# A change to a kernel

A Trainium2 kernel in raw Bass. Each change is traced through the code before it is run; then its result is given, and at the end why.

## The inputs

From the reference program:

~~~python
D_MODEL = 1024
BATCH = 1
SEQ = 256
DEPTH = 1
N_ATTN_HEADS = 8
SUB_HEAD_DIM = 64
V_HEAD_DIM = 2 * SUB_HEAD_DIM
ATTN_WIDTH = N_ATTN_HEADS * V_HEAD_DIM
ROPE_THETA = 10000.0
Q_BLOCK = 128
LAMBDA_BASE = 0.8
LAMBDA_AMP = 0.6
LAMBDA_RATE = 0.3
LRU_WIDTH = 1024
LRU_BLOCKS = 8
LRU_BLOCK_DIM = LRU_WIDTH // LRU_BLOCKS
CONV_WIDTH = 4
CONV_PAD_LEFT = (CONV_WIDTH - 1) // 2
CONV_PAD_RIGHT = CONV_WIDTH - 1 - CONV_PAD_LEFT
LRU_C = 8.0
N_DIRECTIONS = 2
N_GATED_BRANCHES = 2
PROJ_WIDTH = 3 * ATTN_WIDTH + 2 * LRU_WIDTH + N_GATED_BRANCHES * D_MODEL
SPLIT_POINTS = (ATTN_WIDTH, 2 * ATTN_WIDTH, 3 * ATTN_WIDTH,
                3 * ATTN_WIDTH + LRU_WIDTH, 3 * ATTN_WIDTH + 2 * LRU_WIDTH)
N_GROUPS = 4
EXPERTS_PER_GROUP = 4
N_EXPERTS = N_GROUPS * EXPERTS_PER_GROUP
TOP_K_IN_GROUP = 2
EXPERT_HIDDEN = 512
TOKEN_BLOCK = 128
RMS_EPS = 1e-6
DEPTH_2 = 2
HEAD_DIM = 64
N_HEADS = 4
BRANCH_WIDTH = N_HEADS * HEAD_DIM
N_BRANCHES = 4
MLA_Q_RANK = 192
MLA_V_DIM = 64
def setup_inputs(seed=0):
    out = dict(first_inputs(seed))
    for name, value in second_inputs(seed + 1).items():
        if name != "x":
            out[name + "_2"] = value
    return out
def setup_inputs(seed=0):
    import zlib
    import numpy as np
    out = dict(_drawn_inputs(seed))
    spreads = {}
    factors = {'q_norm_gain': 4.316,
     'k_norm_gain': 2.798,
     'lambda_k2': 5.161,
     'lru_ba': 8.0,
     'lru_bi': 5.261,
     'b_group_router': 4.428,
     'b_expert_router': 3.267,
     'mla_q_norm_2': 8.0,
     'mla_kv_norm_2': 8.0,
     'nsa_pos_2': 4.771,
     'nsa_b1_2': 8.0,
     'nsa_b2_2': 8.0,
     'b_merge_2': 8.0}
    for name, (base, spread) in spreads.items():
        noise = np.random.default_rng([zlib.crc32(name.encode()), seed]).standard_normal(out[name].shape)
        drawn = base * np.exp(spread * noise) if base else spread * noise
        out[name] = __import__('jax').numpy.asarray(drawn.astype(out[name].dtype))
    for name, factor in factors.items():
        out[name] = (out[name] * factor).astype(out[name].dtype)
    return out
~~~

## The kernel

This version passes the check below. Parts that the changes do not touch are left out, as marked.

~~~python
import math
from contextlib import ExitStack
import numpy as np
import concourse.bass as bass
from concourse import mybir
P = 128
SEQ = 256
NT = SEQ // P
D = 1024
NC = D // P
PROJ = 7168
HEADS = 8
SUB = 64
VD = 2 * SUB
# ... lines 15 to 22 left out
HD = 64
# ... lines 24 to 33 left out
DENSE, SPARSE, MEDIUM = 3, 12, 4
# ... lines 35 to 48 left out
    at, table = 0, {}
# ... lines 50 to 60 left out
    def __init__(self, eng, sem, base=0):
        self.eng, self.sem, self.base, self.n = eng, sem, base, 0
# ... lines 63 to 69 left out
def two_blocks(nc, w, out, dbg=None):
# ... lines 71 to 73 left out
    with ctx:
        def sb(name, shape, dt=f32):
            return ctx.enter_context(nc.sbuf_tensor(name, shape, dt))
        def sem(name):
            return ctx.enter_context(nc.semaphore(name))
        RAW_SLOTS, MORE_RAW, SPLIT_SLOTS = 4, (9, 10, 5, 6), 2
        raw = sb("weights_raw", [P, RAW_SLOTS, SLOT])
        whi = sb("weights_high", [P, SPLIT_SLOTS, SLOT], f32r)
        wlo = sb("weights_low", [P, SPLIT_SLOTS, SLOT], f32r)
        act_hi = sb("act_high", [P, NC, SEQ], f32r)
        act_lo = sb("act_low", [P, NC, SEQ], f32r)
        with nc.sbuf_tensor("mid_scratch", [P, 2 * SLOT], f32) as mid_scratch:
            pass
        mid_hi = sb("mid_high", [P, NC, SEQ], f32r)
        mid_lo = sb("mid_low", [P, NC, SEQ], f32r)
        x_tm = sb("x_tokens", [P, NT, D])
        par = sb("params", [P, N_PARAMS])
        tiny = sb("tiny", [P, 264])
        layer_par = sb("layer_params", [P, N_LAYER_PARAMS])
# ... lines 93 to 98 stand in the diff
            def over(name, n, dt=f32r):
                return overlay.enter_context(nc.sbuf_tensor(name, [P, n], dt))
            over("moe_scratch", 3 * SLOT, f32)
            whi_third, wlo_third = over("weights_high_third", SLOT), over("weights_low_third", SLOT)
            xn_hi, xn_lo = (over(name, SLOT)[:, :].rearrange("p (t n) -> p t n", t=NT) for name in ("xn_high", "xn_low"))
            picked = [[over(f"picked_{half}{b}", SLOT)[:, :].rearrange("p (c t) -> p c t", c=NC)
                       for half in ("high", "low")] for b in range(2)]
        with ExitStack() as overlay:
# ... lines 107 to 112 stand in the diff
        def fm(n):
            return slot(n).rearrange("p (c t) -> p c t", c=NC)
        def tm(n):
            return slot(n).rearrange("p (t n) -> p t n", t=NT)
        def prm(name, a=0, b=None):
            at, n = PARAMS[name]
            return par[:, at + a:at + (n if b is None else b)]
        def lpar(name, a=0, b=None):
            at, n = LAYER_PARAMS[name]
            return layer_par[:, at + a:at + (n if b is None else b)]
        def bank(b, n=1):
            return psum[:, b * 512:(b + n) * 512]
        ident = prm("ident")
# ... lines 126 to 134 left out
        tile_used = sem("tile_used")
# ... lines 136 to 141 left out
        x_rows = sem("x_rows_complete")
        out_rows = sem("first_rows_out")
# ... lines 144 to 146 left out
        src_ready = sem("turn_source")
# ... lines 148 to 208 left out
        ordered = sem("experts_ordered")
        one_hot = sem("one_hot")
        gathered = sem("gathered")
# ... lines 212 to 217 stand in the diff
        s_turn = sem("sparse_turned")
        s_hi = sem("sparse_hidden_high")
        s_lo = sem("sparse_hidden_low")
        s_out = sem("sparse_out")
# ... lines 222 to 226 left out
        def k_major(m, k0, c0, n=512):
            return m[k0:k0 + 512, c0:c0 + n].rearrange("(k p) n -> p k n", p=P)
# ... lines 229 to 236 left out
        T_LRUO = len(tiles)
# ... lines 238 to 243 left out
        T_MOE = len(tiles)
        tiles += [(None, 512)] * (6 * EXPERTS)
        T_LAYERS = len(tiles)
# ... lines 247 to 260 left out
        SMALL_AT, at = [], T_MOE + 32
# ... lines 262 to 277 left out
        def half_at(part, n):
            return slice(1024 * part, 1024 * part + 2 * n)
        def chunk_at(k, n):
            at = 1024 * (k // 2) + k % 2 * n
            return slice(at, at + n)
# ... lines 283 to 285 left out
        def halves_of(n, r=0):
            return 2 * n + r * 2
        def split_halves(n, r=0):
            return halves_of(n - sum(i < n for i in PLAIN), r)
        def load_tile(sp, i, r=0, source=None):
            before = i - RAW_SLOTS if r else max(earlier_in_slot(i), default=None)
            if before in PLAIN:
                sp.wait_ge(tile_used, halves_of(before + 1))
# ... lines 294 to 300 stand in the diff
        def high(act, i, r=0, parts=(0, 1)):
            n = tiles[i][1]
            raw_landed(act, i, r)
            for part in parts:
                cols = slice(2 * n * part, 2 * n * part + 2 * n)
                if i >= SPLIT_SLOTS:
                    act.wait_ge(tile_used, halves_of(before_in_ring(i), r) + part + 1)
                nc.scalar.activation(hi_tile(i)[:, half_at(part, n)], raw_tile(i, n)[:, cols], ACT.Copy)\
                    .then_inc(hi_ready, 1)
        def low(dve, i, r=0, parts=(0, 1)):
            n = tiles[i][1]
            for part in parts:
                cols = slice(2 * n * part, 2 * n * part + 2 * n)
                dve.wait_ge(hi_ready, split_halves(i, r) + part + 1)
                dve.tensor_tensor(lo_tile(i)[:, half_at(part, n)], raw_tile(i, n)[:, cols],
                                  hi_tile(i)[:, half_at(part, n)].bitcast(f32), ALU.subtract).then_inc(lo_ready, 1)
# ... lines 317 to 320 left out
        xn = tm(11)
# ... lines 322 to 324 left out
        def norm_act(act, k, t):
            nc.scalar.activation(tm(5)[:, t, :], x_tm[:, t, :], ACT.Square, accum_out=n_ss[:, t:t + 1])\
# ... lines 327 to 334 left out
        def norm_dve(dve, k, t):
            scale_dve(dve, k, t)
            dve.tensor_scalar(xn[:, t, :], x_tm[:, t, :], n_rs[:, t:t + 1], None, ALU.mult).then_inc(src_ready, 1)
        def rows_bank(c, t):
            return bank(4 + 2 * t + c // 4)[:, c % 4 * P:(c % 4 + 1) * P]
        def turn_rows_pe(pe, k, src, t):
            pe.wait_ge(src_ready, 2 * k + t + 1)
# ... lines 342 to 366 left out
        def turn_late_pe(pe, k, src, t):
            pe.wait_ge(src_ready, 2 * k + t + 1)
# ... lines 369 to 390 left out
        def passes(a_hi, a_lo, i):
            whole_hi, whole_lo = hi_tile(i), lo_tile(i)
            return ((a_hi, whole_hi), (a_hi, whole_lo), (a_lo, whole_hi))
# ... lines 394 to 396 left out
        def half_used(last, k):
            if k % 2:
                last.then_inc(tile_used, 1)
        def block_start(pe, g, rb=0):
            if g >= 2:
                pe.wait_ge(block_free[g % 2], g // 2 + rb)
        def token_tile(pe, i, g, h, a_hi, a_lo, r=0, rb=0, halves=2, k0=0, k1=4):
            n = tiles[i][1]
            if h == 0 and k0 == 0:
                block_start(pe, g, rb)
            for k in range(k0, k1):
                half_ready(pe, i, k, r)
                for t in range(NT):
                    for q, (a, b) in enumerate(passes(a_hi, a_lo, i)):
                        last = pe.matmul(pair(g)[:, t * 512:t * 512 + n], a[:, 4 * h + k, t * P:(t + 1) * P],
# ... lines 412 to 420 stand in the diff
                return pe.matmul(pair(g)[:, t * 512:t * 512 + n], a[:, c0 + 4 * h + k, t * P:(t + 1) * P],
                                 b[:, chunk_at(k, n)], start=(h == 0 and k == 0 and q == 0),
                                 stop=(h == halves - 1 and k == 3 and q == 2))
            if turn is None:
                for k in range(4):
                    if t == 0:
                        half_ready(pe, i, k, r)
                    for q in range(3):
                        last = one(k, q)
                    if t == NT - 1:
                        half_used(last, k)
                return last
            pe.wait_ge(turned_hi, 4 * turn + 2 * t + h + 1)
            for k in range(4):
                if t == 0:
                    half_ready(pe, i, k, r)
                for q in range(2):
                    one(k, q)
            pe.wait_ge(turned_lo, 4 * turn + 2 * t + h + 1)
            for k in range(4):
                last = one(k, 2)
                if t == NT - 1:
                    half_used(last, k)
            return last
        def first_feature_tile(pe, i, g, a_hi, a_lo, turn):
# ... lines 446 to 454 left out
            for k in range(4):
                if k % 2 == 0:
                    pe.wait_ge(turned_hi, 4 * turn + k // 2 + 1)
                half_ready(pe, i, k)
                some(k, (0, 1))
            for k in range(4):
                if k % 2 == 0:
                    pe.wait_ge(turned_lo, 4 * turn + k // 2 + 1)
# ... lines 463 to 465 left out
        def feature_tile(pe, i, g, h, a_hi, a_lo, r=0, rb=0, k0=0, k1=4):
# ... lines 467 to 502 left out
        def out_tiles(pe, i0, g0, a_hi, a_lo, merged_split, r=0, rb=0):
# ... lines 504 to 507 left out
            for t in range(NT):
                for j in range(2):
                    last = token_rows(pe, i0 + 2 + j, g0 + j, 1, t, a_hi, a_lo, r, rb)
                if t == 0:
                    last.then_inc(out_rows, 1)
        def add_rows(dve, t):
# ... lines 514 to 516 left out
            last.then_inc(x_rows, 1)
        def free_both(dve, count):
            dve.wait_ge(x_rows, count)
            for p in range(2):
                dve.nop().then_inc(block_free[p], 1)
        def first_pe(pe):
# ... lines 523 to 549 left out
            def fill(n):
                for _ in range(n):
# ... lines 552 to 554 left out
                    a_hi, a_lo = (act_hi, act_lo) if i < T_LRUO else (mid_hi, mid_lo)
# ... lines 556 to 569 left out
            def scores(g):
# ... lines 571 to 575 left out
                for hh in range(2):
                    for c in range(2):
                        rows = slice(c * SUB, (c + 1) * SUB)
# ... lines 579 to 620 left out
        def first_act(act):
# ... lines 622 to 634 left out
            def read_block(g):
                act.wait_ge(tile_used, halves_of(2 * g + 2))
# ... lines 637 to 771 left out
        def first_dve(dve):
# ... lines 773 to 941 left out
            def head_scale(t):
# ... lines 943 to 946 left out
                rows = o_tm[:, t, :].rearrange("p (m n) -> p m n", n=VD)
                dve.tensor_tensor(rows, rows, bc(rsq[:, sums], [P, 8, VD]), ALU.mult).then_inc(src_ready, 1)
# ... lines 949 to 991 left out
            dve.wait_ge(out_rows, 1)
            add_rows(dve, 0)
            dve.wait_ge(x_rows, 1)
            norm_dve(dve, 1, 0)
            lows(2)
            dve.wait_ge(tile_used, halves_of(T_OUT + 4))
# ... lines 998 to 1000 left out
        def gate_product(dve, g):
            dve.wait_ge(tile_used, halves_of(2 * g + 2))
# ... lines 1003 to 1034 left out
        place_rank = slot(1)[:, 64:64 + NT * EXPERTS].rearrange("p (t r) -> p t r", t=NT)
        second_rank = slot(1)[:, 96:96 + NT * EXPERTS].rearrange("p (t r) -> p t r", t=NT)
        along, across = slot(1)[:, 128:256], slot(1)[:, 256:257]
        tie_row, row_of = slot(1)[:, 257:273], slot(1)[:, 273:275]
# ... lines 1039 to 1044 stand in the diff
        one_hots = [m[:, 4:6, :] for m in (mid_hi, mid_lo)]
        y_stage = [tm(11)[:, b, :] for b in range(2)]
        def gate_at(i):
            return M0 + 6 if i == 0 else M0 + 4 + 6 * i if i < MEDIUM else SMALL_AT[i - MEDIUM]
# ... lines 1049 to 1057 left out
        def slots_of(i):
            return slice(i % 2 * P, i % 2 * P + P) if i < MEDIUM else slice(i % 4 * 64, i % 4 * 64 + 64)
        def members(q):
            return range(2 * q, 2 * q + 2) if q < 2 else range(4 * q - 4, 4 * q)
        DENSE_TILES = [(d, part, h) for d, part in ((1, "g"), (1, "u"), (1, "d"), (2, "g"), (2, "u"), (3, "g"), (3, "u"),
                                                    (2, "d"), (3, "d")) for h in range(2)]
        DENSE_AT = dict(zip(DENSE_TILES, [M0 + 28, M0 + 29, *AMID, *range(M0 + 92, M0 + 96)]))
        AMID_TILES = [[DENSE_TILES[2 + AMID.index(n)] for n in range(a + 4, a + 6 - j % 2)] for j, a in enumerate(SMALL_AT)]
        D_GATE, D_UP, D_DOWN = ([[M0 + 2 * z, M0 + 2 * z + 1]] + [[DENSE_AT[d, part, h] for h in range(2)]
                                                                  for d in range(1, DENSE + 1)]
# ... lines 1068 to 1072 left out
        def up_tile_by_rows(pe, i, g):
# ... lines 1074 to 1082 left out
            last.then_inc(tile_used, 2)
        def down_tile(pe, i, g, c0=0, halves=False, k0=0, k1=4):
# ... lines 1085 to 1103 left out
        def small_tile(pe, i, out, stationary, first, final):
# ... lines 1105 to 1111 left out
            last.then_inc(tile_used, 2)
# ... lines 1113 to 1116 left out
        def small_gate_up(pe, i):
            q = group_of(i)
            for m, (out, at) in enumerate(((SMALL_GATE, gate_at(i)), (SMALL_UP, up_at(i)))):
                for h in range(2):
                    if i % 4 == 0 and m == 0:
                        pe.wait_ge(picked_hi, 4 * q + 2 + 2 * h)
                    small_tile(pe, at + h, out, lambda k: picked_plain[q - 2][:, 4 * h + k, slots_of(i)], h == 0, h == 1)
        def turn_small(pe, i):
            pe.wait_ge(s_hid, i + 1)
            for c in range(2):
                last = pe.transpose(SMALL_TURNED[:, c * P:(c + 1) * P], hid_n[:, c * P:(c + 1) * P], ident)
            last.then_inc(s_turn, 1)
        def small_down(pe, i):
# ... lines 1130 to 1137 left out
            for k in range(4):
                at = P * (k % 2) + 64 * (k // 2)
                for n, tile in enumerate(tiles_n):
                    last = pe.matmul(small_out_bank(i)[64 * n:64 * n + 64, :], hidT_n[:, at:at + 64],
                                     raw_tile(tile)[:, 512 * k:512 * k + 512], start=(k == 0), stop=(k == 3),
                                     tile_position=(0, 64 * n), skip_group_check=True)
# ... lines 1144 to 1150 stand in the diff
            if n >= 10:
                pe.wait_ge(picked_hi, n - 1)
            elif n >= 2:
# ... lines 1154 to 1174 stand in the diff
            if q == 0:
                return pe.matmul(bank(7)[:, 128 + 40 * t:168 + 40 * t], act_hi[:, k, cols], router_w[:, k, :, :],
                                 start=(n == 0), stop=False, skip_group_check=True)
            return pe.matmul(bank(7)[:, 128 + 40 * t:148 + 40 * t], act_lo[:, k, cols], router_w[:, k, 0, :],
                             start=False, stop=(k == NC - 1), skip_group_check=True)
        def first_routed_tile(pe, i, g, turn):
            block_start(pe, g)
            def some(k, s, q, start=False):
                a, b = passes(act_hi, act_lo, i)[q]
                return pe.matmul(pair(g)[:, s * SEQ:(s + 1) * SEQ], b[:, k * 512 + s * P:k * 512 + (s + 1) * P],
                                 a[:, k, :], start=start, stop=False, skip_group_check=True)
            for k in range(4):
                if k % 2 == 0:
                    pe.wait_ge(turned_hi, 4 * turn + k // 2 + 1)
# ... lines 1189 to 1193 left out
            pe.wait_ge(turned_hi, 4 * turn + 4)
            pe.wait_ge(turned_lo, 4 * turn + 4)
# ... lines 1196 to 1236 left out
        def moe_pe(pe):
# ... lines 1238 to 1259 left out
            for i in range(MEDIUM):
                q, cols = group_of(i), slots_of(i)
                after = (1, None, 2, 3)[i]
# ... lines 1263 to 1269 left out
                if after:
                    gather_chunk(pe, after, 0)
# ... lines 1272 to 1276 left out
                if after:
                    gather_chunk(pe, after, 1)
                if i:
                    pe.wait_ge(s_hid, i)
                item_tile(pe, up_at(i), bank(1), 0, *picked[q % 2], cols, True, False)
                if after:
                    gather_chunk(pe, after, 2)
# ... lines 1284 to 1289 stand in the diff
            pe.wait_ge(s_hid, MEDIUM)
            dense_tile(1, "g", 0)
            turn_hidden(pe, MEDIUM - 1)
            dense_tile(1, "g", 1)
# ... lines 1294 to 1303 left out
            for h in range(2):
                dense_tile(DENSE - 1, "d", h)
            pe.wait_ge(hid_lo, DENSE + 2)
            for t in range(NT):
                for n in range(2):
                    last = token_rows(pe, D_DOWN[DENSE][n], DB_DOWN[DENSE] + n, 0, t, mid_hi, mid_lo, halves=1,
                                      c0=hidden_at(DENSE))
                if t == 0:
                    last.then_inc(out_rows, 1)
        def dense_silu(act, d):
            g = DB_GATE[d]
            act.wait_ge(tile_used, halves_of(D_GATE[d][1] + 1))
# ... lines 1316 to 1320 left out
        def dense_high(act, d):
            g = DB_UP[d]
            act.wait_ge(block_free[g % 2], g // 2 + 1)
            c0 = hidden_at(d)
            nc.scalar.activation(mid_hi[:, c0:c0 + 4, :], hid.rearrange("p (k t) -> p k t", k=4), ACT.Copy)\
                .then_inc(hid_hi, 1)
        def first_hidden_high(act, half):
# ... lines 1328 to 1331 left out
            rows = slice(2 * half, 2 * half + 2)
            nc.scalar.activation(mid_hi[:, rows, :], hid.rearrange("p (k t) -> p k t", k=4)[:, rows, :], ACT.Copy)\
                .then_inc(hid_hi, 1)
        def pick_high(act, n):
            q, c = n // 4, n % 4
            to = picked[q][0] if q < 2 else picked_plain[q - 2]
            act.wait_ge(gathered, n + 1)
# ... lines 1339 to 1342 left out
        def item_silu(act, i):
            act.wait_ge(tile_used, halves_of(gate_at(i) + 2))
# ... lines 1345 to 1347 left out
        def item_high(act, i):
            act.wait_ge(s_turn, i + 1)
            if i:
                act.wait_ge(tile_used, halves_of(down_at(i - 1) + 2))
            nc.scalar.activation(mid_hi[:, 0:4, 0:P], bank(4).rearrange("p (k t) -> p k t", k=4), ACT.Copy)\
# ... lines 1353 to 1358 stand in the diff
        def small_silu(act, i):
            act.wait_ge(tile_used, halves_of(gate_at(i) + 2))
            act.wait_ge(s_hid, i)
            nc.scalar.activation(silu_n, SMALL_GATE, ACT.Silu).then_inc(s_silu, 1)
        def small_turned(act, i):
            act.wait_ge(s_turn, i + 1)
            if i > MEDIUM:
                act.wait_ge(tile_used, halves_of(down_at(i - 1) + 2))
            nc.scalar.activation(hidT_n, SMALL_TURNED, ACT.Copy).then_inc(s_hi, 1)
        def small_out(act, i):
            act.wait_ge(tile_used, halves_of(down_at(i) + 2))
            act.wait_ge(scattered[i % 2], 16 * (i // 2))
            nc.scalar.activation(y_stage[i % 2][:, 0:512], small_out_bank(i), ACT.Copy).then_inc(s_out, 2)
        def moe_act(act):
            roots_ready(act)
            for t in range(NT):
                act.wait_ge(x_rows, 1 + t)
# ... lines 1376 to 1381 left out
            turn_act(act, 2, act_hi, G2)
            high(act, M0 + 2)
            act.wait_ge(src_ready, 6)
            nc.scalar.activation(xn_hi, xn, ACT.Copy).then_inc(xn_split, 1)
# ... lines 1386 to 1404 left out
            for i in range(MEDIUM):
                after = (1, None, 2, 3)[i]
# ... lines 1407 to 1438 left out
        def dense_hidden(dve, d):
            g, g_gate = DB_UP[d], DB_GATE[d]
            dve.wait_ge(tile_used, halves_of(D_UP[d][1] + 1))
# ... lines 1442 to 1446 left out
            c0 = hidden_at(d)
            dve.tensor_tensor(mid_lo[:, c0:c0 + 4, :], hid.rearrange("p (k t) -> p k t", k=4),
                              mid_hi[:, c0:c0 + 4, :].bitcast(f32), ALU.subtract).then_inc(hid_lo, 1)
        def first_hidden(dve, half):
            g, cols = DB_UP[0], slice(512 * half, 512 * half + 512)
            if half:
                dve.wait_ge(tile_used, halves_of(D_UP[0][1] + 1))
# ... lines 1454 to 1458 left out
        def first_hidden_low(dve, half):
            dve.wait_ge(hid_hi, half + 1)
            rows = slice(2 * half, 2 * half + 2)
            dve.tensor_tensor(mid_lo[:, rows, :], hid.rearrange("p (k t) -> p k t", k=4)[:, rows, :],
                              mid_hi[:, rows, :].bitcast(f32), ALU.subtract).then_inc(hid_lo, 1)
        def dense_add(dve, d, n, before):
            g = DB_DOWN[d] + n
            dve.wait_ge(tile_used, halves_of(D_DOWN[d][n] + 1))
# ... lines 1467 to 1583 left out
        def pick_tokens(dve, q):
            if q >= 2:
                dve.wait_ge(place_mm, q - 1)
            for t in range(NT):
                for i in members(q):
                    cols = slots_of(i)
                    last = dve.tensor_scalar(one_hots[q % 2][:, t, cols], along[:, 0:cols.stop - cols.start],
                                             place_rank[:, t, DENSE + i:DENSE + i + 1], None, ALU.is_equal)
            last.then_inc(one_hot, 1)
# ... lines 1593 to 1600 left out
        def pair_places(dve, own, q):
            these = members(q)
            k = len(these)
            sums, at = scratch(2 * k), scratch(k)
            dve.wait_ge(place_mm, q + 1)
            own.done(dve.tensor_copy(sums, bank(7)[:, 64 + 2 * these[0]:64 + 2 * these[0] + 2 * k]))
            own.wait()
            two = sums.rearrange("p (j z) -> p j z", z=2)
            own.done(dve.scalar_tensor_tensor(at, two[:, :, 1], -4.0 * SEQ, two[:, :, 0], ALU.mult, ALU.add))
            own.wait()
            to = place_i[:, these[0]:these[0] + k]
# ... lines 1612 to 1617 stand in the diff
            dve.wait_ge(s_silu, i + 1)
            dve.wait_ge(s_turn, i)
            dve.tensor_tensor(hid_n, SMALL_UP, silu_n, ALU.mult).then_inc(s_hid, 1)
        def item_hidden(dve, i):
            dve.wait_ge(tile_used, halves_of(up_at(i) + 2))
# ... lines 1623 to 1630 left out
        def add_pairs(dve, own, t):
            dve.wait_ge(rows_in[t], 16)
            for z in range(2):
                own.done(dve.scalar_tensor_tensor(x_tm[:, t, :], pair_rows[:, t, z, :], w_top[z][:, t:t + 1],
                                                  x_tm[:, t, :], ALU.mult, ALU.add))
                own.wait()
        def moe_dve(dve, own):
            norm_dve(dve, 1, 1)
            low(dve, M0 + 1)
# ... lines 1640 to 1649 left out
            dve.tensor_tensor(xn_lo, xn, xn_hi.bitcast(f32), ALU.subtract).then_inc(xn_split, 1)
# ... lines 1651 to 1668 left out
            low(dve, M0 + 6)
# ... lines 1670 to 1672 left out
            low(dve, M0 + 7)
# ... lines 1674 to 1676 left out
            low(dve, M0 + 8)
# ... lines 1678 to 1680 left out
            pair_places(dve, own, 0)
            for i in range(MEDIUM):
                after = (1, None, 2, 3)[i]
                for n in range(6 if i else 4):
                    low(dve, gate_at(i) + n + 3)
                    if after and n < 4:
                        if after < 2:
                            pick_low(dve, 4 * after + n)
                    if n == 1 and i:
                        item_low(dve, i - 1)
                    if n == 2 and i in (1, 2):
# ... lines 1692 to 1699 stand in the diff
                beside, *more = AMID_TILES[i - MEDIUM]
                low(dve, DENSE_AT[beside])
                small_hidden(dve, i)
                for tile in more:
                    low(dve, DENSE_AT[tile])
                if i == SPARSE - 1:
                    low(dve, M0 + 92)
# ... lines 1707 to 1711 left out
            low(dve, M0 + 93)
            low(dve, M0 + 94)
            for h in range(2):
# ... lines 1715 to 1733 stand in the diff
        def moe_sp(sp):
            wg, wu, wd = (w[n][0] for n in ("w_expert_gate", "w_expert_up", "w_expert_down"))
            def gate_up(m, at, e):
                for h in range(2):
                    load_tile(sp, at + h, 0, (expert_source(m, e, 512 * h, 0), 512))
            def down(at, e):
                for h in range(2):
                    load_tile(sp, at + h, 0, (expert_source(wd, e, 0, 512 * h), 512))
            def dense_load(tile, e):
# ... lines 1743 to 1745 left out
                load_tile(sp, DENSE_AT[tile], 0, (source, 512))
            gate_up(wg, D_GATE[0][0], 0)
            gate_up(wu, D_UP[0][0], 0)
            down(D_DOWN[0][0], 0)
            sp.wait_ge(ordered, 1)
            def expert(r):
                return sp.value_load(order_i[0:1, r:r + 1], min_val=0, max_val=EXPERTS - 1)
            before = None
            for i in range(MEDIUM):
                e = expert(DENSE + i)
# ... lines 1756 to 1764 left out
            for i in range(MEDIUM, SPARSE):
                e = expert(DENSE + i)
# ... lines 1767 to 1782 left out
        def moe_pool(pool):
            pool.wait_ge(merged_ready, 2)
            pool.iota(along, [[1, P]], base=0, channel_multiplier=0, allow_small_or_imprecise_dtypes=True)
            pool.iota(across, [[0, 1]], base=0, channel_multiplier=1, allow_small_or_imprecise_dtypes=True)
            pool.iota(row_of, [[2 * P, NT]], base=0, channel_multiplier=2, allow_small_or_imprecise_dtypes=True)
            pool.iota(tie_row, [[-1, EXPERTS]], base=EXPERTS - 1, channel_multiplier=0,
# ... lines 1789 to 1796 stand in the diff
                    to, rows, n = pairs[:, :], y_stage[i % 2], 2 * SEQ
                else:
                    to, rows, n = pairs[:, :].rearrange("r (h n) -> (r h) n", h=2), y_stage[i % 2][:, 0:512], 4 * SEQ
                pool.indirect_dma_start(to, bass.IndirectOffsetOnAxis(ap=place_i[:, i:i + 1], axis=0), rows, None,
                                        bounds_check=n - 1, oob_is_err=False).then_inc(scattered[i % 2], 16)
# ... lines 1802 to 1806 left out
        L_TILES, L_BLOCKS = 40, 26
# ... lines 1808 to 1811 left out
        TB, BB = T_LAYERS, T_MOE // 2 + 16
# ... lines 1813 to 1816 left out
        KINDS = ["A", "D", "B", "cmp", "slc", "win"]
# ... lines 1818 to 1853 left out
        STACKED = ("A", "D")
# ... lines 1855 to 1865 left out
        def values_of(kind, kt, h):
# ... lines 1867 to 1870 left out
            at = {"A": AV + HD * h, "D": DV + HD * h, "slc": CVS, "win": CVW}[kind]
            return proj[:, kt, at:at + HD]
        def score_bank(kind, t):
            return pair(BB + D_SCORES) if (kind, t) == ("D", 1) else bank(4, 2)
        def layer_pe(pe, l):
            r, rb = l * L_TILES, l * (L_BLOCKS // 2)
            k = l * 2 + 3
# ... lines 1878 to 1884 stand in the diff
                pe.wait_ge(block_free[(BB + g) % 2], (BB + g) // 2 + 1 + rb)
            def filler(i, k0=0, k1=4):
                if i < W_GATE:
                    token_tile(pe, TB + i, BB + i // 2, i % 2, act_hi, act_lo, r, rb, k0=k0, k1=k1)
                else:
                    n = G.index(i)
                    feature_tile(pe, TB + i, BB + B_GATE + n // 2, n % 2, act_hi, act_lo, r, rb, k0, k1)
            def turn_heads(b, srcs, width):
                for h, src in enumerate(srcs):
                    for t in range(NT):
                        last = pe.transpose(bank(b)[0:width, h * SEQ + t * P:h * SEQ + (t + 1) * P], src(t), ident)
# ... lines 1896 to 1898 left out
            def prepare(kind):
                if kind in ("A", "D"):
# ... lines 1901 to 1952 left out
                elif kind == "cmp":
# ... lines 1954 to 1962 left out
                    for part in range(4):
# ... lines 1964 to 1973 left out
                        last.then_inc(tile_used, 1)
                    filler(G[9], 0, 2)
                    pe.wait_ge(prep_act, 11 + l * 13)
                    pe.transpose(bank(5)[:, 0:P], hid_tm, ident).then_inc(prep_pe, 1)
# ... lines 1978 to 1985 left out
            def scores(g):
# ... lines 1987 to 1989 left out
                if kind in STACKED:
                    for p in range(2):
                        for z in range(2):
                            rows, h = slice(z * HD, (z + 1) * HD), 2 * z + p
# ... lines 1994 to 2055 left out
            for half in range(2):
                for br in range(4):
# ... lines 2058 to 2071 left out
                    last.then_inc(tile_used, 1)
            out_tiles(pe, TB + W_OUT, BB + B_LOUT, act_hi, act_lo, lambda h: pe.wait_ge(mid_lo_ready, 2 * l + 4 + h), r, rb)
        def layer_act(act, l):
            own = Own(act, l_act_own, l * OWN_ACT)
            r, rb = l * L_TILES, l * (L_BLOCKS // 2)
# ... lines 2077 to 2079 left out
            def evict(g):
                n = tiles[TB + 2 * g][1]
                j = COLUMN_BLOCKS[g]
                act.wait_ge(tile_used, halves_of(TB + 2 * g + 2, r))
                src = pair(BB + g).rearrange("p (t n) -> p t n", t=NT)[:, :, 0:n]
                nc.scalar.activation(proj[:, :, 512 * j:512 * j + n], src, ACT.Copy)\
                    .then_inc(block_free[(BB + g) % 2], 1)
            def evicted(g):
                act.wait_ge(block_free[(BB + g) % 2], (BB + g) // 2 + 1 + rb)
# ... lines 2089 to 2091 left out
            def feed_gate(n):
                feed(gate_tile(n))
                if n % 2:
                    g = BB + B_GATE + n // 2
                    act.wait_ge(tile_used, halves_of(TB + gate_tile(n) + 1, r))
# ... lines 2097 to 2102 left out
            act.wait_ge(x_rows, 3 + 2 * l)
# ... lines 2104 to 2108 left out
            act.wait_ge(x_rows, 4 + 2 * l)
# ... lines 2110 to 2138 left out
            def prepare(kind):
# ... lines 2140 to 2171 left out
                elif kind == "cmp":
# ... lines 2173 to 2179 left out
                    act.wait_ge(tile_used, halves_of(TB + W_CMP + 2, r))
# ... lines 2181 to 2274 left out
            def merged_high(half):
                act.wait_ge(merged_ready, 2 * l + 3 + half)
                cs4 = slice(4 * half, 4 * half + 4)
                nc.scalar.activation(act_hi[:, cs4, :], fm(0)[:, cs4, :], ACT.Copy, scale=0.5).then_inc(mid_hi_ready, 1)
# ... lines 2279 to 2289 left out
        def layer_dve(dve, l):
            own = Own(dve, l_dve_own, l * OWN_DVE)
            r, rb = l * L_TILES, l * (L_BLOCKS // 2)
# ... lines 2293 to 2396 left out
            def arguments(g, kind, t, steps=(0, 1)):
# ... lines 2398 to 2403 left out
                if kind == "D":
# ... lines 2405 to 2418 left out
                    if t:
                        dve.nop().then_inc(block_free[(BB + D_SCORES) % 2], 1)
# ... lines 2421 to 2552 left out
            dve.nop().then_inc(src_ready, 2)
            turn_dve(dve, k + 1, mid_hi, mid_lo, HALF, (2, 3))
            for half in range(2):
                g = BB + B_BRANCH - 2 + half
                dve.wait_ge(block_free[g % 2], g // 2 + 1 + rb)
# ... lines 2558 to 2562 left out
            def add_parts(half):
                g = BB + B_BRANCH + 4 * half + 3
                m = merged_part(half, 0)
                dve.wait_ge(block_free[g % 2], g // 2 + 1 + rb)
# ... lines 2567 to 2570 left out
            for half in range(2):
                for br in range(4):
                    g = BB + B_BRANCH + 4 * half + br
                    gate = gates[:, 2048 * br + 1024 * half:2048 * br + 1024 * half + 1024]
                    dve.wait_ge(tile_used, halves_of(TB + branch_tile(half, br), r) + br % 2 + 1)
# ... lines 2576 to 2589 left out
            dve.wait_ge(out_rows, 3 + l)
            add_rows(dve, 0)
            dve.wait_ge(x_rows, 5 + 2 * l)
# ... lines 2593 to 2597 left out
            dve.wait_ge(tile_used, halves_of(TB + W_OUT + 4, r))
# ... lines 2599 to 2607 left out
        def layer_pool(pool, l):
            rb = l * (L_BLOCKS // 2)
            for half in range(2):
                for br in (1, 2):
                    g = BB + B_BRANCH + 4 * half + br
                    pool.wait_ge(block_free[g % 2], g // 2 + 1 + rb)
                pool.tensor_tensor(merged_part(half, 1), merged_part(half, 1), merged_part(half, 2), ALU.add)\
                    .then_inc(branch_added, 1)
        def layer_sp(sp, l):
# ... lines 2617 to 2634 left out
            for half in range(2):
                for br in (0, 2):
                    rows = one("w_branch_2")[:, br:br + 2, :, 512 * half:512 * half + 512]
# ... lines 2638 to 2642 left out
        def last_act(act):
            roots_ready(act)
            for t in range(NT):
                act.wait_ge(x_rows, 3 + 2 * LAYERS + t)
# ... lines 2647 to 2652 left out
        def last_sp(sp):
            for t in range(NT):
                sp.wait_ge(out_ready, t + 1)
                sp.dma_start(out[0][t * P:(t + 1) * P, :], xn[:, t, :]).then_inc(stored, 16)
            sp.wait_ge(stored, 16 * NT)
        @block.sync
        def _(sp):
            for t in range(NT):
                sp.dma_start(x_tm[:, t, :], w["x"][0][t * P:(t + 1) * P, :]).then_inc(x_in[t], 16)
# ... lines 2662 to 2668 left out
        def _(pool):
            pool.wait_ge(lo_ready, halves_of(2))
# ... lines 2671 to 2676 left out
            for l in range(LAYERS):
# ... lines 2678 to 2683 left out
                pool.dma_start(ukv, w["mla_w_ukv_2"][bass.ds(l, 1)].rearrange(flat)).then_inc(layer_in, 16)
# ... lines 2685 to 2741 left out
def pack(inputs):
    cols = lambda a: np.ascontiguousarray(np.asarray(a).reshape(-1, P).T)
    rows = lambda a: np.tile(np.asarray(a).reshape(1, -1), (P, 1))
# ... lines 2745 to 2764 left out
    return np.ascontiguousarray(np.concatenate(parts, axis=1), dtype=np.float32)
def pack_layer(i, l):
    cols = lambda a: np.ascontiguousarray(np.asarray(a).reshape(-1, P).T)
    rows = lambda a: np.tile(np.asarray(a).reshape(1, -1), (P, 1))
# ... lines 2769 to 2789 left out
    arrays.update(params=pack(inputs), masks=masks(), cmp_masks=cmp_masks(),
                  final_gain=np.tile(np.asarray(inputs["final_norm_g_2"]).reshape(1, -1), (P, 1)))
# ... lines 2792 to 2797 left out
~~~

## The check

Each version is built for the chip and then run in the instruction-level simulator with its race detector on. The run must end, and the outputs must be finite and agree with the reference within bounds. A version can fail by a data race, a semaphore race, a deadlock, NaN or inf, wrong values, a read of memory that it has not written, or a refusal by the build. The simulator fills memory that was never written with NaN and refuses most reads of bytes that still belong to an earlier tile.

## Change 1, to the kernel above

~~~diff
--- before.py
+++ after.py
@@ -93,6 +93,7 @@
         extra = sb("extra", [P, 240])
         order_i = sb("expert_order", [P, EXPERTS], mybir.dt.int32)
         place_i = sb("pair_places", [P, SPARSE], mybir.dt.int32)
+        fetch_i = sb("fetched_pairs", [P, 4], mybir.dt.int32)
         with nc.sbuf_tensor("arena", [P, 12 * SLOT], f32) as arena:
             pass
         with ExitStack() as overlay:
@@ -107,6 +108,7 @@
             over("moe_scratch_again", 7 * SLOT, f32)
             pair_rows = over("pair_rows", 2 * SLOT, f32)[:, :].rearrange("p (t z n) -> p t z n", t=NT, z=2)
         pairs = nc.dram_tensor("pairs", (2 * SEQ, D), f32, kind="Internal").ap()
+        pair_inputs = nc.dram_tensor("pair_inputs", (2 * SEQ, D), f32, kind="Internal").ap()
         psum = ctx.enter_context(nc.psum_tensor("psum", [P, 8 * 512], f32))
         def slot(n, k=1):
             return arena[:, n * SLOT:(n + k) * SLOT]
@@ -212,6 +214,9 @@
         picked_hi = sem("picked_high")
         picked_lo = sem("picked_low")
         place_mm = sem("place_products")
+        inputs_out = sem("pair_inputs_stored")
+        fetch_at = sem("fetch_places")
+        fetched = [sem(f"fetched{n}") for n in range(4)]
         placed = sem("places_ready")
         s_silu = sem("sparse_silu")
         s_hid = sem("sparse_hidden")
@@ -294,7 +299,7 @@
             elif before is not None:
                 sp.wait_ge(lo_ready, split_halves(before + 1, r))
             elif i >= RAW_SLOTS:
-                sp.wait_ge(place_mm, 4)
+                sp.wait_ge(gathered, 16)
             src, n = source or tiles[i]
             sp.dma_start(raw_tile(i, n).rearrange("p (k n) -> p k n", k=src.shape[1]), src)\
                 .then_inc(raw_ready[raw_slot(i)], 16)
@@ -412,9 +417,11 @@
                                          b[:, chunk_at(k, n)], start=(h == 0 and k == 0 and q == 0),
                                          stop=(h == halves - 1 and k == 3 and q == 2))
                 half_used(last, k)
-        def token_rows(pe, i, g, h, t, a_hi, a_lo, r=0, rb=0, halves=2, c0=0, turn=None):
+        def token_rows(pe, i, g, h, t, a_hi, a_lo, r=0, rb=0, halves=2, c0=0, turn=None, rows=None):
             n = tiles[i][1]
-            if h == 0 and t == 0:
+            if h == 0 and rows is not None:
+                pe.wait_ge(x_rows, rows + t)
+            elif h == 0 and t == 0:
                 block_start(pe, g, rb)
             def one(k, q):
                 a, b = passes(a_hi, a_lo, i)[q]
@@ -1039,6 +1046,7 @@
         half_row = slot(1)[:, 275:276]
         silu_n, hid_n, hidT_n = (slot(1)[:, a:a + 256] for a in (512, 768, 1024))
         picked_plain = [fm(7), fm(8)]
+        fetched_rows = [tm(5), tm(6)]
         below, ones = mid_hi[:, 6, 0:P], mid_hi[:, 6, P:2 * P]
         sel_r = mid_lo[:, 6, 0:NT * EXPERTS].rearrange("p (t e) -> p t e", t=NT)
         rows_r = mid_lo[:, 6, 32:32 + 2 * NT * EXPERTS].rearrange("p (t r z) -> p t r z", t=NT, z=2)
@@ -1144,7 +1152,7 @@
             last.then_inc(tile_used, 4)
         def gather_chunk(pe, q, c):
             n = 4 * q + c
-            if c == 0:
+            if q < 2 and c == 0:
                 pe.wait_ge(one_hot, q + 1)
             if n == 0:
                 pe.wait_ge(xn_split, 2)
@@ -1154,21 +1162,32 @@
                 pe.wait_ge(picked_lo, n - 1)
             for f in range(2):
                 fb = 2 * c + f
+                if q >= 2:
+                    for z in range(2):
+                        if n % 4 == 0 and f == 0:
+                            pe.wait_ge(fetched[2 * q - 4 + z], 16)
+                        last = pe.transpose(bank(5 + n % 2)[:, f * SEQ + z * P:f * SEQ + (z + 1) * P],
+                                            fetched_rows[q - 2][:, z, fb * P:(fb + 1) * P], ident)
+                    continue
                 for t in range(NT):
                     for z, part in enumerate((xn_hi, xn_lo)):
                         last = pe.matmul(bank(5 + n % 2)[:, f * SEQ:(f + 1) * SEQ], part[:, t, fb * P:(fb + 1) * P],
                                          one_hots[q % 2][:, t, :], start=(t == 0 and z == 0), stop=(t == 1 and z == 1))
             last.then_inc(gathered, 1)
-            if c == 3:
-                for i in members(q):
-                    n = slots_of(i).stop - slots_of(i).start
-                    for at in range(0, P, n):
-                        for t in range(NT):
-                            last = pe.matmul(bank(7)[at:at + n, 64 + 2 * i:66 + 2 * i],
-                                             one_hots[q % 2][:, t, slots_of(i)].bitcast(f32),
-                                             rows_r[:, t, DENSE + i, :].bitcast(f32), start=(t == 0), stop=(t == 1),
-                                             tile_position=(0, at))
-                last.then_inc(place_mm, 1)
+            if q < 2 and c == 3:
+                place_products(pe, q)
+        def place_products(pe, q):
+            if q >= 2:
+                pe.wait_ge(one_hot, q + 1)
+            for i in members(q):
+                n = slots_of(i).stop - slots_of(i).start
+                for at in range(0, P, n):
+                    for t in range(NT):
+                        last = pe.matmul(bank(7)[at:at + n, 64 + 2 * i:66 + 2 * i],
+                                         one_hots[q % 2][:, t, slots_of(i)].bitcast(f32),
+                                         rows_r[:, t, DENSE + i, :].bitcast(f32), start=(t == 0), stop=(t == 1),
+                                         tile_position=(0, at))
+            last.then_inc(place_mm, 1)
         def router_product(pe, n, q):
             t, k = n % 2, n // 2
             cols = slice(t * P, (t + 1) * P)
@@ -1284,6 +1303,8 @@
                 item_tile(pe, up_at(i) + 1, bank(1), 4, *picked[q % 2], cols, False, True)
                 if after:
                     gather_chunk(pe, after, 3)
+                if i in (1, 2):
+                    place_products(pe, i + 1)
                 if i:
                     item_down(pe, i - 1)
             pe.wait_ge(s_silu, MEDIUM)
@@ -1353,6 +1374,8 @@
                 .then_inc(s_hi, 1)
         def item_out(act, i, n):
             act.wait_ge(tile_used, halves_of(down_at(i) + n + 1))
+            if i == 0 and n == 0:
+                act.wait_ge(inputs_out, 64)
             if i >= 2 and n == 0:
                 act.wait_ge(scattered[i % 2], 16 * (i // 2))
             nc.scalar.activation(y_stage[i % 2][:, 512 * n:512 * n + 512], bank(2 + n), ACT.Copy).then_inc(s_out, 1)
@@ -1612,6 +1635,10 @@
             if q < 2:
                 dve.tensor_scalar(to, at, 4.0 * SEQ, None, ALU.add).then_inc(placed, 1)
             else:
+                for j in range(k):
+                    part, z = slice(64 * (j % 2), 64 * (j % 2) + 64), 2 * q - 4 + j // 2
+                    last = dve.tensor_scalar(fetch_i[part, z:z + 1], at[part, j:j + 1], 4.0 * SEQ, None, ALU.add)
+                last.then_inc(fetch_at, 1)
                 dve.tensor_scalar(to, at, 2.0, half_row, ALU.mult, ALU.add).then_inc(placed, 1)
         def small_hidden(dve, i):
             dve.wait_ge(tile_used, halves_of(up_at(i) + 2))
@@ -1692,8 +1719,10 @@
                         pick_tokens(dve, i + 1)
                     if n == 3:
                         item_hidden(dve, i)
-                        if after:
-                            pair_places(dve, own, after)
+                        if after == 1:
+                            pair_places(dve, own, 1)
+                    if n == 4 and i in (1, 2):
+                        pair_places(dve, own, i + 1)
             low(dve, M0 + 31)
             item_low(dve, MEDIUM - 1)
             for i in range(MEDIUM, SPARSE):
@@ -1715,19 +1744,19 @@
                 dense_add(dve, 2, h, DB_DOWN[2] if h else DB_DOWN[1] + 1)
             low(dve, M0 + 95)
             dve.wait_ge(block_free[(DB_DOWN[DENSE - 1] + 1) % 2], (DB_DOWN[DENSE - 1] + 1) // 2 + 1)
-            for t in range(NT):
-                add_pairs(dve, own, t)
-                if t:
-                    dve.wait_ge(tile_used, halves_of(D_DOWN[DENSE][1] + 1))
-                else:
-                    dve.wait_ge(out_rows, 2)
+            def last_sums(t):
                 for n in range(2):
                     o, xs = rows_out(n, t)
                     last = dve.scalar_tensor_tensor(xs, o, cs_rank[:, t, DENSE - 1:DENSE], xs, ALU.mult, ALU.add)
                 last.then_inc(x_rows, 1)
-                if t == 0:
-                    norm_dve(dve, 2, 0)
-                    low(dve, TB)
+            add_pairs(dve, own, 0)
+            dve.wait_ge(out_rows, 2)
+            last_sums(0)
+            add_pairs(dve, own, 1)
+            norm_dve(dve, 2, 0)
+            dve.wait_ge(tile_used, halves_of(D_DOWN[DENSE][1] + 1))
+            last_sums(1)
+            low(dve, TB)
             free_both(dve, 4)
         def expert_source(m, e, k0, c0):
             return m[bass.ds(e, 1)][:, k0:k0 + 512, c0:c0 + 512].rearrange("o (k p) n -> p (o k) n", p=P)
@@ -1789,8 +1818,21 @@
                       allow_small_or_imprecise_dtypes=True).then_inc(counting, 1)
             pool.wait_ge(counting, 1)
             pool.memset(tie_row[:, 0:1], -2.0 * EXPERTS * SEQ).then_inc(counting, 1)
+            pool.wait_ge(src_ready, 6)
+            for z in range(2):
+                for t in range(NT):
+                    pool.dma_start(pair_inputs[t * SEQ:(t + 1) * SEQ, :].rearrange("(p z) n -> p z n", z=2)[:, z, :], xn[:, t, :])\
+                        .then_inc(inputs_out, 16)
             pool.wait_ge(zeroed, 64)
             for i in range(SPARSE):
+                if i < 2:
+                    pool.wait_ge(inputs_out, 64)
+                    pool.wait_ge(gathered, 8)
+                    pool.wait_ge(fetch_at, i + 1)
+                    for z in range(2):
+                        pool.indirect_dma_start(fetched_rows[i][:, z, :], None, pair_inputs[:, :],
+                                                bass.IndirectOffsetOnAxis(ap=fetch_i[:, 2 * i + z:2 * i + z + 1], axis=0),
+                                                bounds_check=2 * SEQ - 1, oob_is_err=False).then_inc(fetched[2 * i + z], 16)
                 pool.wait_ge(s_out, 2 * i + 2)
                 pool.wait_ge(placed, group_of(i) + 1)
                 if i < MEDIUM:
@@ -1878,7 +1920,7 @@
             for t in range(NT):
                 turn_rows_pe(pe, k, xn, t)
                 for i in range(2):
-                    token_rows(pe, TB + i, BB, i, t, act_hi, act_lo, r, rb, turn=k)
+                    token_rows(pe, TB + i, BB, i, t, act_hi, act_lo, r, rb, turn=k, rows=3 + 2 * l)
             for i in range(2, EARLY_A):
                 token_tile(pe, TB + i, BB + i // 2, i % 2, act_hi, act_lo, r, rb)
             def evicted(g):
~~~

### Trace

1. Hunks in order.
   - `fetch_i` [P,4] int32 (16 bytes a partition); DRAM `pair_inputs` (512, 1024); semaphores `inputs_out`, `fetch_at`, four `fetched`.
   - `load_tile`: first use of an extra raw slot waits `gathered` 16 instead of `place_mm` 4.
   - `token_rows`: new `rows` argument waits `x_rows` in place of `block_start`.
   - `fetched_rows` = tm(5), tm(6).
   - `gather_chunk`: for q >= 2, transposes into banks 5/6; `place_products` split out, bank 7, called at i = 1, 2.
   - `item_out`: waits `inputs_out` 64 at i = 0.
   - `pair_places`: writes `fetch_i`; its calls move.
   - MoE tail reordered around `last_sums`.
   - Pool: four stores of `xn`, and indirect loads.
   - `layer_pe` passes `rows=3 + 2 * l`.

2. Space: 16 more bytes in SBUF and six more semaphores; the totals cannot be formed from the printed lines.

3. What owns slots 5 and 6? The overlay takes 3 slots of scratch, slots 3 and 4 for the third weights, then `xn_hi` and `xn_lo`: exactly slots 5 and 6. Their last printed readers are the q = 0, 1 products. Those are gather chunks 0..7, so `pool.wait_ge(gathered, 8)` covers them. PE matmuls finish in program order by the Trainium skill's tensor engine page, so the increment on the last one covers all.

4. Are fetched rows always written? An empty place gives `at` = 0 and index 1024, above 511, so that row is skipped. The bytes left are finite `xn_hi` or `xn_lo` values over the whole 2048-element slot, so no NaN. The matching output places are out of bounds in the scatter as well.

5. Do the indices match? `row_of` has multiplier 2 and step 256, so a place is 2·token + z. The stores put xn[p, t] at row 256t + 2p + z, for both z: the same row. For a present pair, `at` = place − 1024 and +1024 gives 0..511, exact in fp32.

6. `fetch_i` coverage. q = 2: j = 0, 1 write column 0 on partitions 0–63 and 64–127; j = 2, 3 write column 1. q = 3 writes columns 2 and 3. Products at 0 and 64 make `at` valid on both halves. Pool item 0 reads columns 0, 1 and item 1 reads 2, 3. Member j owns slots 64j.., which equal z·128 + 64(j%2): the transpose columns `f * SEQ + z * P` agree. The transpose is fp32 in, fp32 PSUM out, as `turn_small` does. `own.wait()` precedes the reads of `at`, and `fetch_at` sits on the last of four DVE writes in a FIFO engine.

7. `xn` against `y_stage`: both are tm(11). The stores wait `src_ready` 6, the value the Activation engine also takes before `xn_hi`. `item_out` at i = 0 waits `inputs_out` 64, the full count of four DMAs, before overwriting. Item 1 follows on that engine. Whether an omitted line reuses slot 11 in between is not visible.

8. Could the one-hot and bank 7 accesses collide? place_products(2) waits `one_hot` 3, raised by pick_tokens(2) at DVE i = 1, n = 2. That follows pair_places(1) at i = 0. place_products(3) waits `one_hot` 4, at i = 2, n = 2, after pair_places(2) at i = 1, n = 4. So no PE write overlaps the DVE copy. pick_tokens(2) overwrites `one_hots[0]` after `place_mm` 1, and pick_tokens(3) overwrites `one_hots[1]` after 2; both are after those gathers.

9. Does a cycle appear? DVE i = 1 takes lows M0+13..18. With three split slots low(M0+15) needs tile 12 used, the first up tile, which PE runs before place_products(2). That product needs only n = 2. Then item_down(0) uses tile 14, which frees low(M0+17) at n = 4, then pair_places(2) finds `place_mm` 3. Pool fetch 0 follows, and PE meets `fetched[0]`, `fetched[1]` only at i = 2.
   For q = 3: low(M0+21) needs tile 18, place_products(3) precedes item_down(1), and pair_places(3) runs at i = 2, n = 4. Pool first needs `s_out` 2, from item_out(0), which needs only tiles 14, 15 and the stores. PE meets `fetched[2]` at i = 3. Scatter 1 is later than before, but item_out(2) needs only `scattered[0]`. The omitted Activation order is not judged; no printed wait closes a loop.

10. `gathered` 16 for the extra slots (9, 10, 5, 6). It is raised by gather_chunk(3, 3), issued after item 3's `item_tile(pe, up_at(i) + 1, ...)`. So `picked[1]` in 9, 10 and both fetched tiles are already read. The place products no longer touch these slots.

11. Tail. `last_sums(0)` waits `out_rows` 2 and raises `x_rows` to 3. `norm_dve(2, 0)` then overwrites xn[:, 0], after rows_in of both t, while add_pairs(1) touches only x_tm[:, 1]. `last_sums(1)` keeps its `tile_used` wait on the final down tile, whose low M0+95 was already done. `low(dve, TB)` after it cannot be needed by that tile, so nothing is circular.

12. The dropped `block_start` for BB. At l = 0, t = 0 waits `x_rows` 3 and t = 1 waits 4. Down products put row t in `[t * 512]` of each pair, and `last_sums(t)` reads that bank before its increment. At l = 1 the values are 5 and 6, given by `add_rows`. The banks are safe.
   Question: can evict(0) raise `block_free` before `free_both`? evict(0) waits for tiles TB and TB+1. For l = 0 only low(TB) is printed before `free_both`, so TB+1's low comes after the nops. Even unordered, evicted(0) asks one more than the dropped wait did, so both increments are needed. Block BB+1 keeps its wait on the other parity. The later layers' lines around `free_both` are omitted.

13. Weighing: the riskiest new access is the indirect load into the slots of `xn_hi` and `xn_lo`, closed by `pool.wait_ge(gathered, 8)`; second is the dropped block wait, closed by `pe.wait_ge(x_rows, rows + t)`. No printed line yields a fault, so the forecast is a pass, with residual doubt over omitted users of slot 11 and semaphore ordering in later layers.

Verdict before the run: it passes the check (chance of passing: 78 in 100).

### Result

The version passed the check.

## Why change 1 passed

A near version failed with a data race:

~~~text
RaceCondition: Single-core race (core 0)
WRITE(arena) without proper synchronization with prior op READ(arena) that updates pair_inputs_stored to 48, but this WRITE only waited on pair_inputs_stored >= 0. The prior op is SDMA packets on SWDGE queue 0 (qPoolDynamic) engines 0,1,2,3,4,5,6,7,8,9,10,11,12,13,14,15 (#8 on engine 0).
Prior Instruction I-850 :  PL DMACopy out=[dt.float32@pair_inputs_set+1024:[[2048, 128], [1, 1024]]] in=[dt.float32@arena_set+22528:[[24576, 128], [1, 1024]]] queue=qPoolDynamic mode=Copy oob_is_err=True cce_op=AluOpType.bypass single_packet=False ant_dge_precooked=False  update:S[pair_inputs_stored]+=16
[cut]
~~~

From that version to this one:

~~~diff
--- before.py
+++ after.py
@@ -217,5 +217,4 @@
         inputs_out = sem("pair_inputs_stored")
         fetch_at = sem("fetch_places")
-        rows_clear = sem("fetched_rows_clear")
         fetched = [sem(f"fetched{n}") for n in range(4)]
         placed = sem("places_ready")
@@ -1376,4 +1375,6 @@
         def item_out(act, i, n):
             act.wait_ge(tile_used, halves_of(down_at(i) + n + 1))
+            if i == 0 and n == 0:
+                act.wait_ge(inputs_out, 64)
             if i >= 2 and n == 0:
                 act.wait_ge(scattered[i % 2], 16 * (i // 2))
@@ -1829,6 +1830,4 @@
                     pool.wait_ge(gathered, 8)
                     pool.wait_ge(fetch_at, i + 1)
-                    pool.memset(fetched_rows[i], 0.0).then_inc(rows_clear, 1)
-                    pool.wait_ge(rows_clear, i + 1)
                     for z in range(2):
                         pool.indirect_dma_start(fetched_rows[i][:, z, :], None, pair_inputs[:, :],
~~~

The easiest place to break was the new store of `xn`. `xn = tm(11)` and `y_stage` is `tm(11)` too, so the stores into `pair_inputs` read the slot that `item_out` later overwrites. Pool's own `pool.wait_ge(inputs_out, 64)` orders only Pool. The line that orders the Activation write is `if i == 0 and n == 0: act.wait_ge(inputs_out, 64)`: four DMAs at 16 each, so 64 means every store is complete.

The near version lacked that line. Its message names a read at `arena_set+22528`, which is 11 × 2048: slot 11, t = 0. The output at `+1024` is z = 1, and 48 is the third increment, which fits the third store (z = 1, t = 0). The writer "only waited on pair_inputs_stored >= 0". The excerpt does not name the writer; likely it is `item_out(0, 0)` into `y_stage[0]`. The deleted memset does not fit, since it writes slots 5 and 6 after Pool's wait for 64.

The message faults a write that did not wait for the increment of the DMA that reads those bytes; that only the full count means a DMA is complete is in the Trainium skill's DMA page. Before the change no printed DMA read `xn` before `item_out` overwrote it, so no such wait was needed.

On a chip. No chip run of this version is shown, and a pass in the simulator leaves that open.

The trace in hindsight. The forecast was right. Step 7 decided it: it found that `xn` and `y_stage` share tm(11) and closed the overlap with the 64 count. No step's conclusion is false, but the "no longer" of step 10 is loose: the place products read `one_hots` and `rows_r`, which lie in `mid_hi` and `mid_lo`, before the change as well. The closing step ranked the load into slots 5 and 6 as riskiest; the near run failed at slot 11 instead, which step 7 had already closed.

Step 9 rests on left-out definitions of `up_at`, `down_at` and the split ring. Step 12 rests on `rows_out` and `pair`, and step 4's scatter remark on the value of `half_row`. The pass settles, for the simulator, the doubts over other users of slot 11, over semaphore order in later layers, and over the skipped rows left as old finite data.

To carry over. When a change adds a DMA that reads a buffer, list every later writer of those bytes under any alias, on every engine, and check that each is ordered after the reads of all the DMAs, as `item_out` is here by a wait, directly or through an ordered chain, for their full count; a wait on the issuing queue does not by itself cover another engine.
